# A change to a kernel

A Trainium2 kernel in raw Bass. Each change is traced through the code before it is run; then its result is given, and at the end why.

## The inputs

From the reference program:

~~~python
D_MODEL = 1024
BATCH = 1
SEQ = 256
DEPTH = 2
GRID_W = 64
CTX_LEN = 256
D_MIX = D_MODEL
D_LRU = D_MIX // 2
D_CONV = D_MIX - D_LRU
LRU_HEADS = 8
LRU_HEAD_DIM = D_LRU // LRU_HEADS
LRU_CONV_W = 4
LRU_CONV_PAD = (2, 1)
LRU_C = 8.0
CONF_CONV_W = 31
CONF_CONV_PAD = ((CONF_CONV_W - 1) // 2, (CONF_CONV_W - 1) // 2)
D_IN = 2 * D_LRU + 2 * D_CONV
D_FF = 2816
N_EXPERTS = 8
TOP_K = 2
N_DENSE = (DEPTH + 1) // 2
N_MOE = DEPTH // 2
N_MOD = 6
EPS = 1e-6
kernel_name = "hybrid_rglru_conformer_moe_dit"
~~~

The reference program's inputs, by name, type and shape:

~~~text
x: float32 [1, 256, 1024]
c: float32 [1, 1024]
ctx: float32 [1, 256, 1024]
c_ctx: float32 [1024]
w_mod: float32 [2, 1024, 6144]
b_mod: float32 [2, 6144]
norm1_g: float32 [2, 1024]
norm2_g: float32 [2, 1024]
w_in: float32 [2, 1024, 2048]
w_out: float32 [2, 1024, 1024]
lru_conv_w: float32 [2, 4, 512]
lru_conv_b: float32 [2, 512]
lru_wa: float32 [2, 2, 8, 64, 64]
lru_ba: float32 [2, 2, 512]
lru_wx: float32 [2, 2, 8, 64, 64]
lru_bx: float32 [2, 2, 512]
lru_lambda: float32 [2, 2, 512]
conf_dw_w: float32 [2, 31, 512]
conf_dw_b: float32 [2, 512]
conf_ln_g: float32 [2, 512]
conf_ln_b: float32 [2, 512]
ffn_w1: float32 [1, 1024, 2816]
ffn_w3: float32 [1, 1024, 2816]
ffn_w2: float32 [1, 2816, 1024]
moe_router: float32 [1, 1024, 8]
moe_w1: float32 [1, 8, 1024, 2816]
moe_w3: float32 [1, 8, 1024, 2816]
moe_w2: float32 [1, 8, 2816, 1024]
final_g: float32 [1024]
~~~

## The kernel

This version passes the check below. Parts that the changes do not touch are left out, as marked.

~~~python
import numpy as np
import concourse.bass as bass
from concourse import mybir
from concourse.alu_op_type import AluOpType as ALU
F32 = mybir.dt.float32
F32R = mybir.dt.float32r
I32 = mybir.dt.int32
U32 = mybir.dt.uint32
ACT = mybir.ActivationFunctionType
AX = mybir.AxisListType
P = 128
D = 1024
KD = D // P
S = 256
C = 256
T = S + C
DL = 512
# ... lines 18 to 23 stand in the diff
DFF = 2816
NE = 8
NMOD = 6
DEPTH = 2
EPS = 1e-6
UC = 256
UW = KD * UC
CAP = 128
FAR = 1000.0
GW = 2 * PAD + C
RW = RPL + RPR + C
K_ID, K_UP, K_ONE, K_IOTA, K_IOTA8, K_COMB, K_W = 0, 128, 256, 384, 512, 520, 522
# ... lines 36 to 42 stand in the diff
MORE = (2 * S - 1) // (CAP + 1)
ITEMS = NE + MORE
CREDIT = 9
def weight_units():
    units = [("ad", 0, q) for q in range(8)]
    for i in range(8):
        units += [("win", 0, i), ("ad", 0, 8 + 2 * i), ("ad", 0, 9 + 2 * i)]
    units += [("wout", 0, i) for i in range(4)]
    ffn, j = [], 0
    for g, n in enumerate(FFN_GROUPS):
        for _ in range(n):
# ... lines 54 to 63 left out
UNITS = weight_units()
# ... lines 65 to 76 left out
MM_BANKS = 4
def dit_kernel(nc, x, c, ctx, c_ctx, w_mod, b_mod, norm1_g, norm2_g, w_in, w_out,
# ... lines 79 to 84 left out
    def sb(name, shape, dt=F32, at=None):
        size = int(np.prod(shape[1:])) * 4
        size = (size + 31) // 32 * 32
        off = place["at"] if at is None else at
        if at is None:
            place["at"] += size
        assert off + size <= 229368, (name, off + size)
        t = nc.alloc_sbuf_tensor_at(name, [P] + list(shape[1:]), dt, offset=off)
        return t, off, off + size
    K, _, _ = sb("shape_consts", [P, K_W])
    eps, _, _ = sb("eps", [P, 1])
    fg, _, _ = sb("final_g_t", [P, KD])
    mt = [sb(f"mod_t{l}", [P, NMOD * KD, 2])[0] for l in range(DEPTH)]
    amp, _, _ = sb("norm_scale", [P, KD, 2])
    n_items_t, _, _ = sb("n_items", [P, 1], I32)
    item_e, _, _ = sb("item_expert", [P, ITEMS + 1], I32)
    rt, _, _ = sb("router", [P, KD, NE])
    spn, _, _ = sb("decay_rate", [P, DEPTH, 2, 8])
    sp_t, _, _ = sb("softplus_tmp", [P, 4, 8])
    zeros, _, _ = sb("zeros", [P, UC], F32R)
    xT, xT_at, _ = sb("x_t", [P, 2, KD, C])
    raw = [sb(f"raw{s}", [P, UW])[0] for s in range(RING)]
    wh = [sb(f"w_hi{s}", [P, UW], F32R)[0] for s in range(RING)]
    wl = [sb(f"w_lo{s}", [P, UW], F32R)[0] for s in range(RING)]
# ... lines 109 to 118 stand in the diff
    sv, _, _ = sb("silu_c", [P, 2 * KD])
    experts_at = place["at"]
    hH, hH_at, _ = sb("h_hi", [P, KD, T], F32R)
    hL, _, _ = sb("h_lo", [P, KD, T], F32R)
    bdw, _, _ = sb("block_diag", [P, KL, 2, 2, P])
# ... lines 124 to 136 stand in the diff
    gt, _, e_ = sb("g_prod", [P, 2, T], at=nb_at)
    prow, _, e_ = sb("param_rows", [P, 2 * DEPTH + 1, P], at=mix_at)
    xrow, _, e_ = sb("x_rows", [P, 4, D], at=e_)
    pos, _, e_ = sb("pos_t", [P, KD, S], at=e_)
    esg, _, e_ = sb("e_silu", [P, UC], at=scratch)
    egH, _, e_ = sb("e_g_hi", [P, UC], F32R, at=e_)
    egL, _, e_ = sb("e_g_lo", [P, UC], F32R, at=e_)
    yH, _, e_ = sb("y_hi", [P, 2, 512], F32R, at=e_)
    yL, _, e_ = sb("y_lo", [P, 2, 512], F32R, at=e_)
    e_ = max(e_, par_end)
    pick, _, e_ = sb("pick", [P, 2, CAP], F32R, at=e_)
    pickT, _, e_ = sb("pick_t", [P, S], F32R, at=e_)
    tab, _, e_ = sb("slot_table", [P, 2, 2, ITEMS + 1], at=e_)
    cur, _, e_ = sb("slot_now", [P, 2, 2, 1], at=e_)
    cs, _, e_ = sb("slot_weight", [P, 1], at=e_)
    assert e_ >= par_end
    for s in range(RING, RING2):
        t, _, e_ = sb(f"raw{s}", [P, UW], at=e_)
        raw.append(t)
        t, _, e_ = sb(f"w_hi{s}", [P, UW], F32R, at=e_)
        wh.append(t)
        t, _, e_ = sb(f"w_lo{s}", [P, UW], F32R, at=e_)
        wl.append(t)
    ftH, _, _ = sb("f_tok_hi", [P, 2, D], F32R, at=xT_at)
    orow, _, _ = sb("out_rows", [P, 2, D], at=e_)
    ftL, _, e_ = sb("f_tok_lo", [P, 2, D], F32R, at=e_)
    xe_at = e_
    xeH, _, e_ = sb("xe_hi", [P, KD, CAP], F32R, at=e_)
    xeL, _, e_ = sb("xe_lo", [P, KD, CAP], F32R, at=e_)
    fT, _, e3 = sb("f_t", [P, KD, S], at=xe_at)
    lg, _, e3 = sb("logits", [P, 2, NE], at=e3)
    pr, _, e3 = sb("probs", [P, 2, NE], at=e3)
    top, _, e3 = sb("top8", [P, 2, 8], at=e3)
    tix, _, e3 = sb("top8_index", [P, 2, 8], U32, at=e3)
    tif, _, e3 = sb("top8_index_f", [P, 2, 8], at=e3)
    oh, _, e3 = sb("one_hots", [P, 2, 2, NE], at=e3)
    mask, _, e3 = sb("mask", [P, 2, NE], at=e3)
    col, _, e3 = sb("route_cols", [P, 2, 8], at=e3)
    over, _, e3 = sb("overflow", [P, 2, NE], at=e3)
    sel, _, e3 = sb("selected", [P, 2, NE], at=e3)
    onesf, _, e3 = sb("ones8", [P, NE], at=e3)
    item_f, _, e3 = sb("item_expert_f", [P, ITEMS + 1], at=e3)
    num_f, _, e3 = sb("n_items_f", [P, 1], at=e3)
    assert e3 <= 229368
# ... lines 181 to 190 stand in the diff
        e_hi e_lo e_used e_silu e_prod g_tr e_gH e_gL y_mm y_hi y_lo comb_mm acc_done
        pick_done gather_mm pick_mm pickT_done cs_done xe_hi xe_lo fin_tr fin_out pad_zero bd_zero""".split()
    sem = {n: nc.alloc_semaphore(n) for n in names}
    unit_full = [nc.alloc_semaphore(f"unit_full{s}") for s in range(RING)]
    e_full = [nc.alloc_semaphore(f"e_full{s}") for s in range(RING2)]
    def inc(ins, name, n=1):
        return ins.then_inc(sem[name], n)
    def split3(hi_l, lo_l, hi_r, lo_r):
        return ((hi_l, hi_r), (hi_l, lo_r), (lo_l, hi_r))
    def layer_par(l, row, n=1):
        return par[:, 2 * l, row:row + n]
    def tap(l, t, c_):
        return par[:, 2 * l + 1, t * KL + c_:t * KL + c_ + 1]
    def side(l, kind):
        return 0 if l == 0 or kind == "rec" else 1
    def cols(full):
# ... lines 207 to 213 stand in the diff
            n += 1
            MM[(kind, a, i if kind == "ad" else 2 * i + h)] = n
        USED.append(n)
    AT = {unit: u for u, unit in enumerate(UNITS)}
    RES = {("wout", 0): 0, ("f2", 0): KD, ("f2", 1): 2 * KD, ("f2", 2): 3 * KD, ("wout", 1): 4 * KD,
           (0, 2): KD, (1, 1): 4 * KD, (1, 2): 5 * KD}
    HL = {("norm", 0, 1): KD, ("mix", 0): 2 * KD, ("norm", 0, 2): 3 * KD, ("norm", 1, 1): 4 * KD, ("mix", 1): 5 * KD}
    ROOT = {(0, 1): 1, ("mix", 0): 1, ("ln", 0): 2 + 2 * KL, (0, 2): 3 + 2 * KL, (1, 1): 4 + 2 * KL, ("mix", 1): 4 + 2 * KL,
            ("ln", 1): 5 + 4 * KL, (1, 2): 6 + 4 * KL, "final": 7 + 4 * KL}
    LN_STEPS = 2 * KL + 1
    DECAY_ALL = 3 * DEPTH
    ROUTE_MASKS = 7 + 12 * 2
    ROUTE_ALL = ROUTE_MASKS + 2 * 2 + 5 + MORE * (3 + 5 * 2) + 1
    def unit_src(kind, a, i):
# ... lines 228 to 234 stand in the diff
            w = ffn_w1 if kind == "f1" else ffn_w3
            return w[0, :, i * UC:(i + 1) * UC].rearrange("(k p) n -> p k n", p=P)
        r0 = sum(FFN_GROUPS[:a]) * UC
        r1 = r0 + FFN_GROUPS[a] * UC
        return ffn_w2[0, r0:r1, i * UC:(i + 1) * UC].rearrange("(k p) n -> p k n", p=P)
    def unit_k(kind, a):
        return 2 * FFN_GROUPS[a] if kind == "f2" else KD
    PARAM_DMAS = 11 * DEPTH + DEPTH + 3
    ROW_PARTS = [(2 * l, R_END) for l in range(DEPTH)] + [(2 * l + 1, TAPS * KL) for l in range(DEPTH)] + [(4, R_MEND)]
    block = nc.Block()
    with block:
        @block.sync
        def _(sp):
# ... lines 248 to 255 left out
            def load(x, t, kind, j, e):
# ... lines 257 to 260 left out
                if kind == "w2":
                    src = w[0, bass.ds(e, 1), f, :].rearrange("a (k p) n -> p (a k) n", p=P)
                    dst = raw[s][:, :].rearrange("p (k n) -> p k n", k=2)
                else:
                    src = w[0, bass.ds(e, 1), :, f].rearrange("a (k p) n -> p (a k) n", p=P)
                    dst = raw[s][:, :].rearrange("p (k n) -> p k n", k=KD)
                sp.dma_start(dst, src).then_inc(e_full[s], 16)
# ... lines 268 to 292 left out
        def _(pool):
# ... lines 294 to 297 left out
            def load_block_diag(l):
                for kind, w in enumerate((lru_wa, lru_wx)):
                    for d in range(2):
                        for odd in range(2):
                            src = w[l, d, odd:NH:2, :, :].rearrange("c i j -> i c j")
                            dst = bdw[DH * odd:DH * (odd + 1), :, d, kind, DH * odd:DH * (odd + 1)]
                            inc(pool.dma_start(dst, src), "bd_in", 16)
            pool.wait_ge(sem["bd_zero"], 1)
            load_block_diag(0)
            counts = {"low": 0}
            def low(dst, hi, k):
                pool.wait_ge(sem["hH_done"], counts["low"] + 1)
                inc(nc.gpsimd.tensor_tensor(dst, h32[:, counts["low"] % 2, k], hi.bitcast(F32), ALU.subtract), "hL_done")
                counts["low"] += 1
# ... lines 312 to 331 stand in the diff
                        pool.wait_ge(sem["gH_done"], j + 1)
                        s = j % KD
# ... lines 334 to 336 left out
        def _(act):
            def copy(dst, src, scale=1.0):
                return nc.scalar.activation(dst, src, ACT.Copy, scale=scale)
            def rows(tile, at, src):
                n = src.shape[0]
                inc(act.dma_start(prow[at:at + n, tile, :], src), "params_in", 16)
# ... lines 343 to 372 left out
            act.wait_ge(sem["decay_done"], 2)
            for l in range(DEPTH):
                inc(nc.scalar.activation(sp_t[:, 2 + l, :], sp_t[:, l, :], ACT.Exp, scale=-1.0), "decay_exp")
            def hi(u):
# ... lines 377 to 379 left out
                if u >= RING:
                    act.wait_ge(sem["mm_done"], USED[u - RING])
# ... lines 382 to 390 left out
            def round_h(dst, n_sel):
                act.wait_ge(sem["h32_done"], cnt["h32"] + 1)
                inc(copy(dst, h32[:, cnt["h32"] % 2, n_sel]), "hH_done")
                cnt["h32"] += 1
            def norm(l, which, full):
# ... lines 396 to 403 left out
                inc(nc.scalar.activation(r_, bank[B_ST][:, 0:n], ACT.Sqrt, scale=1.0 / D, bias=eps[:, 0:1]), "root_done")
                if (l, which) != (1, 2):
                    for k in range(KD):
                        round_h(hH[:, k, cols(full)], cols(full))
            def row_out(l, q):
                n = l * 24 + q
# ... lines 410 to 444 stand in the diff
                squares([((cv[:, c_, :, :] if full == 0 else cv[:, c_, 1, :]), w) for c_ in range(KL)])
                act.wait_ge(sem["sum_mm"], cnt["sq"])
                inc(nc.scalar.activation(rstd[:, 0:w], bank[B_ST][:, 0:w], ACT.Sqrt, scale=1.0 / DL, bias=eps[:, 0:1]), "root_done")
                for c_ in range(KL):
                    act.wait_ge(sem["ln_step"], LN_STEPS * l + KL + 1 + c_ + 1)
                    k = cnt["h32"]
                    act.wait_ge(sem["hL_done"], k - 1)
                    src = cv[:, c_, :, :] if full == 0 else cv[:, c_, 1, :]
                    inc(nc.scalar.activation(h32[:, k % 2, n], src, ACT.Silu, scale=layer_par(l, R_LNG + c_),
                                             bias=layer_par(l, R_LNB + c_)), "h32_done")
                    round_h(hH[:, KL + c_, n], n)
            hi(0)
            hi(1)
            for u, (kind, a, i) in enumerate(UNITS):
                if u + 2 < NU:
# ... lines 460 to 486 stand in the diff
                        act.wait_ge(sem["mm_done"], MM[("f1", a if kind == "f3" else 0, j)])
                        if j >= 4:
                            act.wait_ge(sem["g_prod"], j - 3)
                        inc(nc.scalar.activation(sg[:, j % 4, :], bank[h][:, :], ACT.Silu), "silu_out")
                    for h in range(2):
                        j = 2 * i + h
                        act.wait_ge(sem["g_prod"], j + 1)
                        if j % KD == 0 and j:
                            act.wait_ge(sem["mm_done"], MM[("f2", j // KD - 1, 7)])
                        inc(copy(gH[:, j % KD, :], gt[:, j % 2, :]), "gH_done")
# ... lines 497 to 565 left out
        def _(dve):
            V = nc.vector
            state = dict(step=0, h32=0, cv=0, rs=0)
            def step(ins):
                inc(ins, "dve_step")
                state["step"] += 1
                dve.wait_ge(sem["dve_step"], state["step"])
            for k in range(KD):
# ... lines 574 to 576 left out
                b_ = bank[k % 4]
# ... lines 578 to 589 left out
            for l in range(DEPTH):
                dve.wait_ge(sem["decay_exp"], l + 1)
                z, z2, p_ = sp_t[:, l, :], spn[:, l, 0, :], spn[:, l, 1, :]
                v_ = sp_t[:, 2 + l, :]
# ... lines 594 to 604 left out
                inc(V.tensor_scalar(spn[:, l, 0, :], z, -LRU_C, None, ALU.mult), "decay_done")
                inc(V.tensor_scalar(spn[:, l, 1, :], z, LRU_C, None, ALU.mult), "decay_done")
# ... lines 607 to 618 left out
            def norm(l, which, full):
                n = T if full == 0 else C
                sh, sc = (0, KD) if which == 1 else (3 * KD, 4 * KD)
                g_ = layer_par(l, R_N1 if which == 1 else R_N2, KD)
# ... lines 623 to 631 left out
                dve.wait_ge(sem["root_done"], ROOT[(l, which)])
                step(V.reciprocal(rstd[:, 0:n], rstd[:, 0:n]))
                for k in range(KD):
                    src = xT[:, :, k, :] if full == 0 else xT[:, 1, k, :]
                    r_ = rstd[:, 0:n].rearrange("p (s n) -> p s n", s=2) if full == 0 else rstd[:, 0:n]
                    t_ = norm_t[:, 0:n].rearrange("p (s n) -> p s n", s=2) if full == 0 else norm_t[:, 0:n]
                    if k:
                        dve.wait_ge(sem["fT_done" if (l, which) == (1, 2) else "h32_done"], k if (l, which) == (1, 2) else state["h32"])
                    step(V.tensor_tensor(t_, src, r_, ALU.mult))
                    if (l, which) == (1, 2):
                        inc(V.tensor_scalar(fT[:, k, :], norm_t[:, 0:n], amp[:, k, 0:1], mt[l][:, sh + k, 0:1], ALU.mult, ALU.add), "fT_done")
                        continue
                    m_ = state["h32"]
                    if m_ >= 2:
                        dve.wait_ge(sem["hL_done"], m_ - 1)
                    if full == 0:
# ... lines 648 to 705 stand in the diff
                    return cv[:, c_, :, :] if full == 0 else cv[:, c_, 1, :]
                def two(ap):
                    return ap.rearrange("p (s n) -> p s n", s=2) if full == 0 else ap
                for c_ in range(KL):
                    inc(V.scalar_tensor_tensor(sel(c_), two(bank[B_ST][:, 0:w]), -1.0 / DL, sel(c_), ALU.mult, ALU.add), "ln_step")
                dve.wait_ge(sem["root_done"], ROOT[("ln", l)])
# ... lines 712 to 715 left out
                state["h32"] += KL
            def residual(l, k, b_, full, gate):
# ... lines 718 to 720 left out
                inc(V.scalar_tensor_tensor(xT[:, 1, k, :], lat, mt[l][:, gate + k, 0:1], xT[:, 1, k, :], ALU.mult, ALU.add), "res_done")
            lo(0)
            lo(1)
            conv_at = 0
            for u, (kind, a, i) in enumerate(UNITS):
                if u + 2 < NU:
                    lo(u + 2)
                if kind == "win" and i == 0:
                    norm(a, 1, 0)
                    conv_at = 0
                    inc(V.memset(glu[:, :, :, 0:PAD], 0.0), "pad_zero")
# ... lines 732 to 739 stand in the diff
                    full = side(a, "x")
# ... lines 741 to 756 stand in the diff
                    for h in range(2):
                        k = 2 * i + h
# ... lines 759 to 762 left out
                        dve.wait_ge(sem["mm_done"], MM[("wout", a, k)])
                        residual(a, k, bank[k % MM_BANKS], full, 2 * KD)
                if kind == "f3":
                    for h in range(2):
                        j = 2 * i + h
                        dve.wait_ge(sem["mm_done"], MM[("f3", a, j)])
# ... lines 769 to 772 left out
                if kind == "f2":
                    for h in range(2):
                        k = 2 * i + h
                        dve.wait_ge(sem["mm_done"], MM[("f2", a, k)])
# ... lines 777 to 786 stand in the diff
            def rstep(ins):
                inc(ins, "route_step")
# ... lines 789 to 869 left out
            C_BANKS = (B_C, B_G, B_G + 1, B_C)
            def accumulate(x, f):
                dve.wait_ge(sem["comb_mm"], x * 4 + f + 1)
                b_ = bank[C_BANKS[f]]
# ... lines 874 to 918 left out
            dve.wait_ge(sem["root_done"], ROOT["final"])
# ... lines 920 to 924 left out
        def _(pe):
            mm = nc.tensor.matmul
# ... lines 927 to 944 left out
            def transpose_rows():
                while pending:
                    l, q = pending.pop()
                    n = l * 24 + q
                    pe.wait_ge(sem["row_out"], n + 1)
                    if n == 24:
                        pe.wait_ge(sem["mod_ready"], 4)
                    for h in range(2):
                        o_ = (2 * q + h) * 2
# ... lines 954 to 957 left out
            def sums(n, count, w):
                for k in range(count):
                    pe.wait_ge(sem["sq_done"], st["sq"] + 1)
                    inc(mm(bank[B_ST][:, 0:n], w, sq[:, st["sq"] % 2, 0:n], start=(k == 0), stop=(k == count - 1)), "sum_mm")
                    st["sq"] += 1
            def chunk(dst, u, k_n, h, rH, rL, sel):
                s = u % RING
                n = 0
                for k in range(k_n):
                    w_ = slice(k * UC + h * P, k * UC + (h + 1) * P)
                    for l_, r_ in split3(wh[s], wl[s], rH, rL):
# ... lines 969 to 989 stand in the diff
                inc(last, "ln_mm")
# ... lines 991 to 997 stand in the diff
                    sums(T, KD, ones)
                    pe.wait_ge(sem["hL_done"], HL[("norm", a, 1)])
                if kind == "wout" and i == 0:
                    transpose_rows()
                    mix(a)
                if kind == "f1" and i == 0:
                    sums(T, KD, ones)
                    pe.wait_ge(sem["hL_done"], HL[("norm", 0, 2)])
                pe.wait_ge(sem["lo_done"], u + 1)
# ... lines 1007 to 1015 stand in the diff
                                      stop=(k == KD - 1 and w_ is wl[s]))
                    inc(last, "mm_done")
                elif kind == "win":
                    full = side(a, "rec" if win_kind(i) == "rec" else "x")
# ... lines 1020 to 1035 stand in the diff
                        inc(last, "mm_done")
                elif kind in ("f1", "f3"):
                    for h in range(2):
# ... lines 1039 to 1043 left out
                        last = chunk(bank[(0 if kind == "f1" else 2) + h][:, :], u, KD, h, hH, hL, slice(0, T))
                        inc(last, "mm_done")
                elif kind == "f2":
                    for h in range(2):
                        k_ = 2 * i + h
                        if k_ == 0:
                            pe.wait_ge(sem["gL_done"], 2 * sum(FFN_GROUPS[:a + 1]))
                        if k_ < 2:
                            pe.wait_ge(sem["silu_out"], 2 * sum(FFN_GROUPS[:a + 1]))
                        if k_ >= MM_BANKS:
                            pe.wait_ge(sem["res_done"], RES[("f2", a)] + k_ - MM_BANKS + 1)
                        last = chunk(bank[k_ % MM_BANKS][:, :], u, 2 * FFN_GROUPS[a], h, gH, gL, slice(0, T))
                        inc(last, "mm_done")
# ... lines 1057 to 1062 stand in the diff
            for t in range(2):
                tok = slice(t * P, (t + 1) * P)
                for k in range(KD):
                    last = mm(bank[0][:, t * NE:(t + 1) * NE], fT[:, k, tok], rt[:, k, :], start=(k == 0), stop=(k == KD - 1))
# ... lines 1067 to 1102 left out
            def e_up(x, t, kind, j):
                s = slot(kind, j)
                pe.wait_ge(sem["e_lo"], x * EUNITS + t * 6 + order(kind, j) + 1 + CREDIT)
                m_ = 0
                h = ("w1", "w3").index(kind)
                dst = bank[B_H + j % 2][:, h * UC:(h + 1) * UC]
# ... lines 1109 to 1150 left out
            C_BANKS = (B_C, B_G, B_G + 1, B_C)
# ... lines 1152 to 1226 left out
~~~

## The check

Each version is built for the chip and then run in the instruction-level simulator with its race detector on. The run must end, and the outputs must be finite and agree with the reference within bounds. A version can fail by a data race, a semaphore race, a deadlock, NaN or inf, wrong values, a read of memory that it has not written, or a refusal by the build. The simulator fills memory that was never written with NaN and refuses most reads of bytes that still belong to an earlier tile.

## Change 1, to the kernel above

~~~diff
--- before.py
+++ after.py
@@ -18,6 +18,10 @@
 KL = DL // P
 NH, DH = 8, 64
 TAPS, PAD = 31, 15
+POOL_CHUNK, DVE_CHUNKS, PE_CHUNK = 0, (1, 2), 3
+DIAGS = 4
+PE_TAPS = 5
+WIN_BANKS = 3
 RTAPS, RPL, RPR = 4, 2, 1
 LRU_C = 8.0
 DIN = 4 * DL
@@ -36,7 +40,9 @@
 R_BMOD, R_N1, R_N2, R_CW, R_CB, R_BA, R_BX, R_LAM, R_DWB, R_LNG, R_LNB, R_END = (
     0, 48, 56, 64, 80, 84, 92, 100, 108, 112, 116, 120)
 R_C, R_CC, R_FG, R_MEND = 0, 8, 16, 24
-WIN_COLS = [1536, 1792, 1024, 1280, 0, 256, 512, 768]
+WIN_BASE = {"rec": 0, "gelu": DL, "values": 2 * DL, "gates": 3 * DL}
+WIN = [("gates", 0), ("values", 0), ("rec", 0), ("gates", 1), ("values", 1), ("rec", 1), ("gelu", 0), ("gelu", 1)]
+LRU_AT = {3: 0, 4: 1, 6: 2, 7: 3}
 FFN_GROUPS = [4, 4, 3]
 NCH = DFF // UC
 EUNITS = 3 * NCH
@@ -109,10 +115,12 @@
     scratch = place["at"]
     gate_r, nb_at, _ = sb("decay_a", [P, 2, T])
     root, _, _ = sb("root", [P, 2, T])
-    h32, _, _ = sb("h32", [P, 2, T])
+    h32, h32_at, _ = sb("h32", [P, 2, T])
+    assert DIAGS * P + 2 * C <= 2 * T
     sq, _, _ = sb("squares", [P, 2, T], at=nb_at)
     rstd, _, _ = sb("rstd", [P, T], at=nb_at + 4096)
     norm_t, _, _ = sb("norm_tmp", [P, T], at=nb_at + 6144)
+    diag, _, _ = sb("tap_diags", [P, DIAGS, P], at=h32_at)
     par, _, par_end = sb("params_t", [P, 2 * DEPTH + 1, P])
     mrow, _, _ = sb("mod_rows", [P, 2, UC])
     smat, _, _ = sb("silu_c_cols", [P, KD, P], F32R)
@@ -124,13 +132,13 @@
     mix_at = place["at"]
     glu, _, _ = sb("glu_pad", [P, KL, 2, GW])
     cv, _, _ = sb("conv_out", [P, KL, 2, C])
-    rpad, rpad_at, _ = sb("rec_pad", [P, KL, 2, RW])
+    rpad, _, _ = sb("rec_pad", [P, 2, 2, RW])
     rc, _, _ = sb("rec_conv", [P, KL, T])
     gg, _, _ = sb("gelu_gate", [P, KL, T])
     yy, _, _ = sb("scan_sum", [P, KL, T])
-    rg, _, _ = sb("rec_gate", [P, 2, T], at=rpad_at)
-    ig, _, _ = sb("in_gate", [P, 2, T], at=rpad_at + 4096)
-    assert 2 * RW * KL * 4 >= 8192
+    pv, _, _ = sb("pool_product", [P, 2, C], at=h32_at + DIAGS * P * 4)
+    rg, _, _ = sb("rec_gate", [P, 2, T])
+    ig, _, _ = sb("in_gate", [P, 2, T])
     gH, _, e_ = sb("g_hi", [P, KD, T], F32R, at=mix_at)
     gL, _, e_ = sb("g_lo", [P, KD, T], F32R, at=e_)
     sg, _, e_ = sb("silu_out", [P, 4, T], at=e_)
@@ -181,10 +189,11 @@
     bank = [nc.alloc_psum_tensor(f"bank{b}", [P, 512], F32) for b in range(8)]
     B_H, B_T, B_Y, B_G, B_C = 0, 2, 3, 5, 7
     B_ROW, B_MT, B_ST = 4, 6, 7
+    B_GATE = (5, B_ST)
     names = """consts_in params_in x_in bd_in x_out params_t x_tr x_ready params_ready silu_ready cols_ready
         memset_done hi_done lo_done row_out mt_mm mod_ready decay_done decay_exp
         sq_done sum_mm root_done norm_step h32_done hH_done hL_done
-        mm_done gates_done glu_done rec_done gelu_done rconv_done conv_step
+        mm_done gates_done glu_done rec_done gelu_done rconv_done conv_step pool_conv pe_conv diag_done pe_conv_out
         bd_mm sig_done act_step dve_step ig_done root_in scan_done lru_done ln_mm ln_step ln_act
         res_done silu_out g_prod gH_done gL_done fT_done
         router_in logits_mm route_step route_exp pos_mm items_done tok_tr tokH tokL
@@ -207,7 +216,20 @@
         return slice(0, T) if full == 0 else slice(C, T)
     NU = len(UNITS)
     def win_kind(i):
-        return ("gates", "values", "rec", "gelu")[i // 2]
+        return WIN[i][0]
+    def win_chunk(t):
+        return 2 * WIN[t // 2][1] + t % 2
+    def win_col(i):
+        return WIN_BASE[WIN[i][0]] + WIN[i][1] * UC
+    def pe_taps(u):
+        for l in range(DEPTH):
+            n = u - AT[("win", l, 6)]
+            if n >= 0 and u < AT[("wout", l, 0)]:
+                return l, min(n * PE_TAPS, TAPS), min((n + 1) * PE_TAPS, TAPS)
+        return None
+    def lru_rest(u):
+        if u and UNITS[u - 1][0] == "win":
+            return LRU_AT.get(UNITS[u - 1][2])
     MM, USED, n = {}, [], 0
     for kind, a, i in UNITS:
         for h in range(1 if kind == "ad" else 2):
@@ -228,7 +250,7 @@
         if kind == "ad":
             return w_mod[a, :, i * UC:(i + 1) * UC].rearrange("(k p) n -> p k n", p=P)
         if kind == "win":
-            return w_in[a, :, WIN_COLS[i]:WIN_COLS[i] + UC].rearrange("(k p) n -> p k n", p=P)
+            return w_in[a, :, win_col(i):win_col(i) + UC].rearrange("(k p) n -> p k n", p=P)
         if kind == "wout":
             return w_out[a, :, i * UC:(i + 1) * UC].rearrange("(k p) n -> p k n", p=P)
         if kind in ("f1", "f3"):
@@ -312,20 +334,42 @@
             def norm_low(full):
                 for k in range(KD):
                     low(hL[:, k, cols(full)], hH[:, k, cols(full)], cols(full))
+            def conv(l):
+                full = side(l, "x")
+                c_ = POOL_CHUNK
+                o_ = cv[:, c_, :, :] if full == 0 else cv[:, c_, 1, :]
+                v_ = pv[:, :, :] if full == 0 else pv[:, 1, :]
+                pool.wait_ge(sem["hL_done"], counts["low"])
+                pool.wait_ge(sem["glu_done"], KL * l + c_ + 1)
+                pool.wait_ge(sem["pad_zero"], 4 * (l + 1))
+                for t in range(TAPS):
+                    done = l * (2 * TAPS - 1) + 2 * t
+                    g_ = glu[:, c_, :, t:t + C] if full == 0 else glu[:, c_, 1, t:t + C]
+                    if t == 0:
+                        inc(nc.gpsimd.tensor_scalar(o_, g_, tap(l, t, c_), layer_par(l, R_DWB + c_), ALU.mult, ALU.add), "pool_conv")
+                    else:
+                        pool.wait_ge(sem["pool_conv"], done - 1)
+                        inc(nc.gpsimd.tensor_scalar(v_, g_, tap(l, t, c_), None, ALU.mult), "pool_conv")
+                        pool.wait_ge(sem["pool_conv"], done)
+                        inc(nc.gpsimd.tensor_tensor(o_, o_, v_, ALU.add), "pool_conv")
+            def diagonals(l):
+                for t in range(TAPS):
+                    n = l * TAPS + t
+                    if t < DIAGS:
+                        pool.wait_ge(sem["hL_done"], counts["low"])
+                    else:
+                        pool.wait_ge(sem["pe_conv"], n - DIAGS + 1)
+                    inc(nc.gpsimd.tensor_scalar(diag[:, t % DIAGS, :], K[:, K_ID:K_ID + P], tap(l, t, PE_CHUNK), None, ALU.mult), "diag_done")
             norm_low(0)
             for l in range(DEPTH):
                 full = side(l, "x")
-                for c_ in range(KL):
-                    for d in range(2):
-                        n = (l * KL + c_) * 2 + d
-                        pool.wait_ge(sem["sig_done"], 4 * (l * KL + c_) + 4)
-                        inc(nc.gpsimd.tensor_tensor(ig[:, d, :], ig[:, d, :], rc[:, c_, :], ALU.mult), "ig_done")
-                    low(hL[:, c_, cols(full)], hH[:, c_, cols(full)], cols(full))
+                conv(l)
+                diagonals(l)
                 if l == 0:
                     pool.wait_ge(sem["bd_mm"], 4 * KL)
                     load_block_diag(1)
-                for c_ in range(KL):
-                    low(hL[:, KL + c_, cols(full)], hH[:, KL + c_, cols(full)], cols(full))
+                for k in range(KD):
+                    low(hL[:, k, cols(full)], hH[:, k, cols(full)], cols(full))
                 if l == 0:
                     norm_low(0)
                     for j in range(2 * sum(FFN_GROUPS)):
@@ -410,35 +454,37 @@
                 act.wait_ge(sem["mm_done"], MM[("ad", l, q)])
                 if n >= 2:
                     act.wait_ge(sem["mt_mm"], n - 1)
-                inc(copy(mrow[0:4, n % 2, :], bank[B_ROW + n % 2][0:4, 0:UC]), "row_out")
+                inc(copy(mrow[0:4, n % 2, :], bank[B_ROW][0:4, 0:UC]), "row_out")
+            def gate_sigmoids(l, c_, kd):
+                g_ = l * KL + c_
+                if g_ > 0:
+                    act.wait_ge(sem["scan_done" if kd else "root_in"], 2 * g_)
+                for d in range(2):
+                    act.wait_ge(sem["bd_mm"], 4 * g_ + 2 * kd + d + 1)
+                    b_ = layer_par(l, (R_BA, R_BX)[kd] + d * KL + c_)
+                    inc(nc.scalar.activation((rg, ig)[kd][:, d, :], bank[B_GATE[d]][:, :], ACT.Sigmoid, bias=b_), "sig_done")
+            def decays(l, c_):
+                g_ = l * KL + c_
+                act.wait_ge(sem["decay_done"], DECAY_ALL)
+                act.wait_ge(sem["sig_done"], 4 * g_ + 2)
+                for d in range(2):
+                    inc(nc.scalar.activation(gate_r[:, d, :], rg[:, d, :], ACT.Exp,
+                                             scale=spn[:, l, 0, d * KL + c_:d * KL + c_ + 1]), "act_step")
+                act.wait_ge(sem["act_step"], 6 * g_ + 2)
+                for d in range(2):
+                    inc(nc.scalar.activation(rg[:, d, :], rg[:, d, :], ACT.Tanh,
+                                             scale=spn[:, l, 1, d * KL + c_:d * KL + c_ + 1]), "act_step")
+                if g_ > 0:
+                    act.wait_ge(sem["lru_done"], g_)
+                for d in range(2):
+                    inc(nc.scalar.activation(root[:, d, :], gate_r[:, d, :], ACT.Square), "act_step")
+                for d in range(2):
+                    act.wait_ge(sem["root_in"], 2 * g_ + d + 1)
+                    inc(nc.scalar.activation(root[:, d, :], root[:, d, :], ACT.Sqrt), "root_done")
             def mix(l):
                 full = side(l, "x")
                 n = cols(full)
                 for c_ in range(KL):
-                    g_ = l * KL + c_
-                    act.wait_ge(sem["decay_done"], DECAY_ALL)
-                    act.wait_ge(sem["rconv_done"], RTAPS * KL * (l + 1))
-                    for kd in range(2):
-                        for d in range(2):
-                            act.wait_ge(sem["bd_mm"], 4 * g_ + 2 * kd + d + 1)
-                            if kd == 0 and d == 0 and g_ > 0:
-                                act.wait_ge(sem["scan_done"], 2 * g_)
-                            dst = (rg, ig)[kd][:, d, :]
-                            b_ = layer_par(l, (R_BA, R_BX)[kd] + d * KL + c_)
-                            inc(nc.scalar.activation(dst, bank[2 * kd + d][:, :], ACT.Sigmoid, bias=b_), "sig_done")
-                    act.wait_ge(sem["sig_done"], 4 * g_ + 4)
-                    for d in range(2):
-                        inc(nc.scalar.activation(gate_r[:, d, :], rg[:, d, :], ACT.Exp,
-                                                 scale=spn[:, l, 0, d * KL + c_:d * KL + c_ + 1]), "act_step")
-                    act.wait_ge(sem["act_step"], 6 * g_ + 2)
-                    for d in range(2):
-                        inc(nc.scalar.activation(rg[:, d, :], rg[:, d, :], ACT.Tanh,
-                                                 scale=spn[:, l, 1, d * KL + c_:d * KL + c_ + 1]), "act_step")
-                    for d in range(2):
-                        inc(nc.scalar.activation(root[:, d, :], gate_r[:, d, :], ACT.Square), "act_step")
-                    for d in range(2):
-                        act.wait_ge(sem["root_in"], 2 * g_ + d + 1)
-                        inc(nc.scalar.activation(root[:, d, :], root[:, d, :], ACT.Sqrt), "root_done")
                     round_h(hH[:, c_, n], n)
                 w = T if full == 0 else C
                 act.wait_ge(sem["ln_step"], LN_STEPS * l + KL)
@@ -460,27 +506,36 @@
                     hi(u + 2)
                 if kind == "win" and i == 0:
                     norm(a, 1, 0)
+                if lru_rest(u) is not None:
+                    gate_sigmoids(UNITS[u - 1][1], lru_rest(u), 1)
+                    decays(UNITS[u - 1][1], lru_rest(u))
                 if kind == "wout" and i == 0:
                     mix(a)
                 if kind == "f1" and i == 0:
                     norm(0, 2, 0)
                 if kind == "ad":
                     row_out(a, i)
+                if kind == "win" and win_kind(i) == "values" and i in LRU_AT:
+                    gate_sigmoids(a, LRU_AT[i], 0)
                 if kind == "win" and win_kind(i) != "values":
                     full = side(a, "rec" if win_kind(i) == "rec" else "x")
                     n = T if full == 0 else C
                     for h in range(2):
                         t = 2 * i + h
-                        c_ = t % KL
+                        c_ = win_chunk(t)
                         act.wait_ge(sem["mm_done"], MM[("win", a, t)])
-                        b_ = bank[t % MM_BANKS][:, 0:n]
+                        b_ = bank[t % WIN_BANKS][:, 0:n]
                         if win_kind(i) == "gates":
                             dst = cv[:, c_, :, :] if full == 0 else cv[:, c_, 1, :]
                             inc(nc.scalar.activation(dst, b_, ACT.Sigmoid), "gates_done")
                         elif win_kind(i) == "rec":
-                            inc(copy(rpad[:, c_, :, RPL:RPL + C], b_.rearrange("p (s n) -> p s n", s=2)), "rec_done")
+                            if c_ >= 2:
+                                act.wait_ge(sem["rconv_done"], RTAPS * (KL * a + 2))
+                            inc(copy(rpad[:, c_ % 2, :, RPL:RPL + C], b_.rearrange("p (s n) -> p s n", s=2)), "rec_done")
                         else:
                             inc(nc.scalar.activation(gg[:, c_, cols(full)], b_, ACT.Gelu_apprx_tanh), "gelu_done")
+                        if h == 0 and i in LRU_AT:
+                            gate_sigmoids(a, LRU_AT[i], 0)
                 if kind == "f3":
                     for h in range(2):
                         j = 2 * i + h
@@ -648,58 +703,73 @@
                         step(V.tensor_scalar(h32[:, m_ % 2, 0:C], norm_t[:, 0:C], amp[:, k, 1:2], mt[l][:, sh + k, 1:2], ALU.mult, ALU.add))
                         inc(V.tensor_scalar(h32[:, m_ % 2, C:T], norm_t[:, C:T], amp[:, k, 0:1], mt[l][:, sh + k, 0:1], ALU.mult, ALU.add), "h32_done")
                     state["h32"] += 1
-            CONV = [(t, c_) for t in range(TAPS) for c_ in range(KL)]
+            CONV = [(t, c_) for c_ in DVE_CHUNKS for t in range(TAPS)]
             def conv(l, a, b):
                 full = side(l, "x")
                 for m_ in range(a, min(b, len(CONV))):
                     t, c_ = CONV[m_]
                     base = l * len(CONV)
+                    if t == 0:
+                        dve.wait_ge(sem["glu_done"], KL * l + c_ + 1)
                     g_ = glu[:, c_, :, t:t + C] if full == 0 else glu[:, c_, 1, t:t + C]
                     o_ = cv[:, c_, :, :] if full == 0 else cv[:, c_, 1, :]
                     if t == 0:
                         inc(V.tensor_scalar(o_, g_, tap(l, t, c_), layer_par(l, R_DWB + c_), ALU.mult, ALU.add), "conv_step")
                     else:
-                        dve.wait_ge(sem["conv_step"], base + m_ - KL + 1)
+                        dve.wait_ge(sem["conv_step"], base + m_)
                         inc(V.scalar_tensor_tensor(o_, g_, tap(l, t, c_), o_, ALU.mult, ALU.add), "conv_step")
-            def mix(l, conv_at):
-                full = side(l, "x")
-                n = cols(full)
-                dve.wait_ge(sem["rec_done"], KL * (l + 1))
+            def rec_conv(l, pair):
+                dve.wait_ge(sem["rec_done"], KL * l + 2 * pair + 2)
                 dve.wait_ge(sem["pad_zero"], 4 * (l + 1))
                 for t in range(RTAPS):
-                    for c_ in range(KL):
-                        m_ = RTAPS * KL * l + t * KL + c_
-                        src = rpad[:, c_, :, t:t + C]
+                    for h in range(2):
+                        c_ = 2 * pair + h
+                        src = rpad[:, h, :, t:t + C]
                         dst = rc[:, c_, :].rearrange("p (s n) -> p s n", s=2)
                         w_ = layer_par(l, R_CW + t * KL + c_)
                         if t == 0:
                             inc(V.tensor_scalar(dst, src, w_, layer_par(l, R_CB + c_), ALU.mult, ALU.add), "rconv_done")
                         else:
-                            dve.wait_ge(sem["rconv_done"], m_ - KL + 1)
+                            dve.wait_ge(sem["rconv_done"], RTAPS * (KL * l + 2 * pair) + 2 * (t - 1) + h + 1)
                             inc(V.scalar_tensor_tensor(dst, src, w_, dst, ALU.mult, ALU.add), "rconv_done")
-                per = (len(CONV) - conv_at + KL - 1) // KL
+            def recurrence(l, c_):
+                n = cols(side(l, "x"))
+                g_ = l * KL + c_
+                for d in range(2):
+                    dve.wait_ge(sem["sig_done"], 4 * g_ + 3 + d)
+                    inc(V.tensor_tensor(ig[:, d, :], ig[:, d, :], rc[:, c_, :], ALU.mult), "ig_done")
+                for d in range(2):
+                    dve.wait_ge(sem["act_step"], 6 * g_ + 5 + d)
+                    inc(V.scalar_tensor_tensor(root[:, d, :], root[:, d, :], 1.0, rg[:, d, :], ALU.add, ALU.mult), "root_in")
+                for d in range(2):
+                    dve.wait_ge(sem["root_done"], ROOT[("mix", l)] + 2 * c_ + d + 1)
+                    dve.wait_ge(sem["ig_done"], 2 * g_ + d + 1)
+                    step(V.tensor_tensor(ig[:, d, :], ig[:, d, :], root[:, d, :], ALU.mult))
+                inc(V.tensor_tensor_scan(yy[:, c_, :], gate_r[:, 0, :], ig[:, 0, :], 0.0, ALU.mult, ALU.add), "scan_done")
+                step(V.tensor_tensor_scan(root[:, 1, 0:C][:, ::-1], gate_r[:, 1, 0:C][:, ::-1], ig[:, 1, 0:C][:, ::-1], 0.0, ALU.mult, ALU.add))
+                inc(V.tensor_tensor_scan(root[:, 1, C:T][:, ::-1], gate_r[:, 1, C:T][:, ::-1], ig[:, 1, C:T][:, ::-1], root[:, 1, 0:1], ALU.mult, ALU.add), "scan_done")
+                dve.wait_ge(sem["scan_done"], 2 * g_ + 2)
+                inc(V.tensor_tensor(yy[:, c_, n], yy[:, c_, n], root[:, 1, n], ALU.add), "lru_done")
+            def mix(l, conv_at):
+                full = side(l, "x")
+                n = cols(full)
+                dve.wait_ge(sem["lru_done"], KL * (l + 1))
+                dve.wait_ge(sem["pe_conv"], TAPS * (l + 1))
+                dve.wait_ge(sem["pool_conv"], (l + 1) * (2 * TAPS - 1))
+                o_ = cv[:, PE_CHUNK, :, :] if full == 0 else cv[:, PE_CHUNK, 1, :]
+                b_ = bank[WIN_BANKS][:, :].rearrange("p (s n) -> p s n", s=2) if full == 0 else bank[WIN_BANKS][:, 0:C]
+                inc(V.tensor_scalar(o_, b_, layer_par(l, R_DWB + PE_CHUNK), None, ALU.add), "pe_conv_out")
                 for c_ in range(KL):
-                    g_ = l * KL + c_
-                    conv(l, conv_at + per * c_, conv_at + per * (c_ + 1))
-                    for d in range(2):
-                        dve.wait_ge(sem["act_step"], 6 * g_ + 6)
-                        inc(V.scalar_tensor_tensor(root[:, d, :], root[:, d, :], 1.0, rg[:, d, :], ALU.add, ALU.mult), "root_in")
-                    for d in range(2):
-                        dve.wait_ge(sem["root_done"], ROOT[("mix", l)] + 2 * c_ + d + 1)
-                        dve.wait_ge(sem["ig_done"], 2 * g_ + d + 1)
-                        step(V.tensor_tensor(ig[:, d, :], ig[:, d, :], root[:, d, :], ALU.mult))
-                    inc(V.tensor_tensor_scan(yy[:, c_, :], gate_r[:, 0, :], ig[:, 0, :], 0.0, ALU.mult, ALU.add), "scan_done")
-                    step(V.tensor_tensor_scan(root[:, 1, 0:C][:, ::-1], gate_r[:, 1, 0:C][:, ::-1], ig[:, 1, 0:C][:, ::-1], 0.0, ALU.mult, ALU.add))
-                    inc(V.tensor_tensor_scan(root[:, 1, C:T][:, ::-1], gate_r[:, 1, C:T][:, ::-1], ig[:, 1, C:T][:, ::-1], root[:, 1, 0:1], ALU.mult, ALU.add), "scan_done")
-                    dve.wait_ge(sem["scan_done"], 2 * g_ + 2)
-                    step(V.tensor_tensor(yy[:, c_, n], yy[:, c_, n], root[:, 1, n], ALU.add))
                     m_ = state["h32"]
                     if m_ >= 2:
                         dve.wait_ge(sem["hL_done"], m_ - 1)
                     dve.wait_ge(sem["gelu_done"], KL * l + c_ + 1)
                     inc(V.tensor_tensor(h32[:, m_ % 2, n], yy[:, c_, n], gg[:, c_, n], ALU.mult), "h32_done")
                     state["h32"] += 1
+                conv(l, conv_at, len(CONV))
                 dve.wait_ge(sem["conv_step"], (l + 1) * len(CONV))
+                dve.wait_ge(sem["pool_conv"], (l + 1) * (2 * TAPS - 1))
+                dve.wait_ge(sem["pe_conv_out"], l + 1)
                 dve.wait_ge(sem["ln_mm"], l + 1)
                 w = T if full == 0 else C
                 def sel(c_):
@@ -732,8 +802,12 @@
                     inc(V.memset(glu[:, :, :, PAD + C:GW], 0.0), "pad_zero")
                     inc(V.memset(rpad[:, :, :, 0:RPL], 0.0), "pad_zero")
                     inc(V.memset(rpad[:, :, :, RPL + C:RW], 0.0), "pad_zero")
+                if lru_rest(u) is not None:
+                    recurrence(UNITS[u - 1][1], lru_rest(u))
                 if kind == "wout" and i == 0:
                     mix(a, conv_at)
+                if u and UNITS[u - 1][0] == "win" and win_kind(UNITS[u - 1][2]) == "rec":
+                    rec_conv(UNITS[u - 1][1], WIN[UNITS[u - 1][2]][1])
                 if kind == "f1" and i == 0:
                     norm(0, 2, 0)
                 if kind == "win" and win_kind(i) == "values":
@@ -741,16 +815,15 @@
                     n = T if full == 0 else C
                     for h in range(2):
                         t = 2 * i + h
-                        c_ = t % KL
+                        c_ = win_chunk(t)
                         dve.wait_ge(sem["mm_done"], MM[("win", a, t)])
                         dve.wait_ge(sem["gates_done"], KL * a + c_ + 1)
-                        b_ = bank[t % MM_BANKS][:, 0:n]
+                        b_ = bank[t % WIN_BANKS][:, 0:n]
                         if full == 0:
                             inc(V.tensor_tensor(glu[:, c_, :, PAD:PAD + C], b_.rearrange("p (s n) -> p s n", s=2), cv[:, c_, :, :], ALU.mult), "glu_done")
                         else:
                             inc(V.tensor_tensor(glu[:, c_, 1, PAD:PAD + C], b_, cv[:, c_, 1, :], ALU.mult), "glu_done")
-                    if i == 3:
-                        dve.wait_ge(sem["glu_done"], KL * (a + 1))
+                    if i == 1:
                         dve.wait_ge(sem["pad_zero"], 4 * (a + 1))
                 if kind == "wout":
                     full = side(a, "x")
@@ -777,10 +850,12 @@
                         residual(0, k, bank[k % MM_BANKS], 0, 5 * KD)
                 if kind == "ad" and a == 1 and i == 23:
                     mods(1, 2)
-                for lay, more in ((0, 4), (1, 8)):
-                    if AT[("win", lay, 3)] < u < AT[("wout", lay, 0)]:
-                        conv(lay, conv_at, conv_at + more)
-                        conv_at += more
+                for lay, more in ((0, 4), (1, 10)):
+                    if AT[("win", lay, 1)] < u < AT[("wout", lay, 0)]:
+                        most = len(CONV) // 2 if u < AT[("win", lay, 4)] else len(CONV)
+                        to = min(conv_at + more, most)
+                        conv(lay, conv_at, to)
+                        conv_at = max(conv_at, to)
             inc(V.memset(col[:, 0, 6:7], 0.0), "e_lo", CREDIT)
             norm(1, 2, 1)
             rs = {"n": 0}
@@ -969,21 +1044,30 @@
                         last = mm(dst, l_[:, w_], r_[:, k, sel], start=(n == 0), stop=(n == 3 * k_n - 1))
                         n += 1
                 return last
+            def gate_map(l, c_, kd):
+                g_ = l * KL + c_
+                pe.wait_ge(sem["rconv_done"], RTAPS * (KL * l + c_ // 2 * 2 + 2))
+                pe.wait_ge(sem["bd_in"], 16 * 8 * (l + 1))
+                for d in range(2):
+                    m_ = 4 * g_ + 2 * kd + d
+                    if m_ >= 2:
+                        pe.wait_ge(sem["sig_done"], m_ - 1)
+                    inc(mm(bank[B_GATE[d]][:, :], bdw[:, c_, d, kd, :], rc[:, c_, :], start=True, stop=True), "bd_mm")
+            def conv(l, a, b):
+                full = side(l, "x")
+                for t in range(a, b):
+                    pe.wait_ge(sem["diag_done"], l * TAPS + t + 1)
+                    dst = bank[WIN_BANKS][:, :].rearrange("p (s n) -> p s n", s=2) if full == 0 else bank[WIN_BANKS][:, 0:C]
+                    src = glu[:, PE_CHUNK, :, t:t + C] if full == 0 else glu[:, PE_CHUNK, 1, t:t + C]
+                    inc(mm(dst, diag[:, t % DIAGS, :], src, start=(t == 0), stop=(t == TAPS - 1)), "pe_conv")
             def mix(l):
                 full = side(l, "x")
                 w = T if full == 0 else C
-                pe.wait_ge(sem["gelu_done"], KL * (l + 1))
-                for c_ in range(KL):
-                    g_ = l * KL + c_
-                    pe.wait_ge(sem["rconv_done"], RTAPS * KL * l + (RTAPS - 1) * KL + c_ + 1)
-                    pe.wait_ge(sem["bd_in"], 16 * 8 * (l + 1))
-                    for kd in range(2):
-                        for d in range(2):
-                            b_ = 2 * kd + d
-                            if c_:
-                                pe.wait_ge(sem["sig_done"], 4 * (g_ - 1) + b_ + 1)
-                            inc(mm(bank[b_][:, :], bdw[:, c_, d, kd, :], rc[:, c_, :], start=True, stop=True), "bd_mm")
-                pe.wait_ge(sem["conv_step"], (l + 1) * TAPS * KL)
+                conv(l, pe_taps(AT[("wout", l, 0)] - 1)[2], TAPS)
+                pe.wait_ge(sem["sig_done"], 4 * KL * (l + 1))
+                pe.wait_ge(sem["conv_step"], (l + 1) * TAPS * len(DVE_CHUNKS))
+                pe.wait_ge(sem["pool_conv"], (l + 1) * (2 * TAPS - 1))
+                pe.wait_ge(sem["pe_conv_out"], l + 1)
                 for c_ in range(KL):
                     last = mm(bank[B_ST][:, 0:w], ones, cv[:, c_, :, :] if full == 0 else cv[:, c_, 1, :],
                               start=(c_ == 0), stop=(c_ == KL - 1))
@@ -991,7 +1075,6 @@
                 pe.wait_ge(sem["ln_step"], LN_STEPS * l + KL)
                 sums(w, KL, ones)
                 pe.wait_ge(sem["hL_done"], HL[("mix", l)])
-                pe.wait_ge(sem["sig_done"], 4 * KL * (l + 1))
             for u, (kind, a, i) in enumerate(UNITS):
                 if kind == "win" and i == 0:
                     transpose_rows()
@@ -1007,9 +1090,9 @@
                 s = u % RING
                 if kind == "ad":
                     n = a * 24 + i
-                    if n >= 2:
-                        pe.wait_ge(sem["row_out"], n - 1)
-                    b_ = bank[B_ROW + n % 2][:, 0:UC]
+                    if n >= 1:
+                        pe.wait_ge(sem["row_out"], n)
+                    b_ = bank[B_ROW][:, 0:UC]
                     for k in range(KD):
                         for w_ in (wh[s], wl[s]):
                             last = mm(b_, smat[:, k, :], w_[:, k * UC:(k + 1) * UC], start=(k == 0 and w_ is wh[s]),
@@ -1020,16 +1103,21 @@
                     w = T if full == 0 else C
                     for h in range(2):
                         t = 2 * i + h
-                        if t >= MM_BANKS:
-                            free = {"gates": "gates_done", "values": "glu_done", "rec": "rec_done"}[win_kind((t - 4) // 2)]
-                            pe.wait_ge(sem[free], KL * a + t % KL + 1)
-                        last = chunk(bank[t % MM_BANKS][:, 0:w], u, KD, h, hH, hL, cols(full))
+                        if t >= WIN_BANKS:
+                            free = {"gates": "gates_done", "values": "glu_done", "rec": "rec_done", "gelu": "gelu_done"}
+                            last_t = t - WIN_BANKS
+                            pe.wait_ge(sem[free[win_kind(last_t // 2)]], KL * a + win_chunk(last_t) + 1)
+                        last = chunk(bank[t % WIN_BANKS][:, 0:w], u, KD, h, hH, hL, cols(full))
                         inc(last, "mm_done")
+                        if i in LRU_AT:
+                            gate_map(a, LRU_AT[i], h)
                 elif kind == "wout":
                     full = side(a, "x")
                     w = T if full == 0 else C
                     for h in range(2):
                         k_ = 2 * i + h
+                        if k_ == 0:
+                            pe.wait_ge(sem["gelu_done"], KL * (a + 1))
                         if k_ >= MM_BANKS:
                             pe.wait_ge(sem["res_done"], RES[("wout", a)] + k_ - MM_BANKS + 1)
                         last = chunk(bank[k_ % MM_BANKS][:, 0:w], u, KD, h, hH, hL, cols(full))
@@ -1057,6 +1145,8 @@
                 transpose_rows()
                 if kind == "ad":
                     pending.append((a, i))
+                if pe_taps(u):
+                    conv(*pe_taps(u))
             sums(S, KD, ones)
             pe.wait_ge(sem["fT_done"], KD)
             pe.wait_ge(sem["router_in"], 16)
~~~

### Trace

1. Hunks in order.
- Constants: POOL_CHUNK 0, DVE_CHUNKS (1,2), PE_CHUNK 3, DIAGS, PE_TAPS, WIN_BANKS = 3; WIN order and LRU_AT.
- SBUF: `diag` and `pv` on h32; `rpad` halved; `rg`, `ig` given their own space.
- PSUM: B_GATE = (5, 7); `ad` keeps only bank 4.
- Semaphores: pool_conv, pe_conv, diag_done, pe_conv_out.
- Helpers: win_chunk, win_col, pe_taps, lru_rest.
- Pool: chunk 0 convolution and tap diagonals.
- ACT: sigmoids and decays move into the win units.
- DVE: recurrence and rec_conv split out; convolution of chunks 1 and 2.
- PE: gate_map, chunk 3 convolution in bank 3, new bank waits.

2. Space. `rpad` falls from 8288 to 2·2·259·4 = 4144 (padded 4160); rg and ig add 8192, so growth is 4064 bytes. The printed allocations excluding the rings come to 137312 after the change. A ring slot is 24576; the old total of 133248 with four would be 231552, above 229368, so RING is at most 3 and the new sum at most 211040 plus a start offset that is left out. The margin is about 18 KB before that start offset. `diag` is 4·128·4 = 2048 and `pv` 2048: together exactly the 4096 of h32.

3. Is the column map kept? gates 3·512 = 1536 and 1792, values 1024 and 1280, rec 0 and 256, gelu 512 and 768: the same columns, permuted consistently through `win_chunk`.

4. Win banks, t%3. t=3 waits gates_done 1 (t=0, chunk 0). t=6 waits glu_done 2 (t=3). t=7 waits rec_done 1. t=9 waits gates_done 3 (t=6, chunk 2). t=12 waits glu_done 4 (t=9). t=15 waits gelu_done 1 (t=12). Each names the previous reader of the same bank. Readers of t=13..15 are covered at wout by `pe.wait_ge(sem["gelu_done"], KL * (a + 1))`, which replaces the wait removed from mix.

5. Bank 3 holds an open group while win, ad and gate matmuls run. The Trainium skill's PSUM page limits what a start clears to the output's bank and quadrants; the others go to banks 0-2, 4, 5, 6 and 7. DVE reads bank 3 after pe_conv reaches 31(l+1), and PE waits pe_conv_out before wout reaches k_=3. Tap counts: layer 0 has win 6, ad, ad, win 7, ad, ad, so 30 taps, and mix runs 30..31. In layer 1 any taps left likewise start from `pe_taps(...)[2]`. All 31 occur once.

6. Does PE read glu chunk 3 before it exists? There is no glu_done wait in `conv`. The first call is after win 6, whose t=12 waited glu_done 4(a+1). Padding comes through diag_done, since Pool waited pad_zero first. Both orders hold.

7. Gate banks: m = 4g+2kd+d waits sig_done m−1, the sigmoid of m−2, same bank by parity. sig_done runs kd0 d0, d1, kd1 d0, d1 for each chunk, because kd1 is issued at the unit after the chunk's win and before the next chunk's kd0. Bank 7 goes back to the layer-norm sums after `sig_done, 4 * KL * (l + 1)`.

8. rg, ig, gate_r, root. For c=1: rg write waits root_in 2 (DVE has read rg); ig write waits scan_done 2; gate_r is written after that same wait; root Square waits lru_done 1. DVE waits act_step 6g+5+d, the d-th Square, after both Tanh on the FIFO ACT queue. Sqrt waits root_in per d. ROOT["mix"] bases still match, eight per layer.

9. rpad slots. Chunks 2 and 3 overwrite 0 and 1 after rconv_done 4(4a+2): 8 in layer 0, 24 in layer 1, which is all of pair 0. rec_conv's internal wait, base+2(t−1)+h+1, is the previous tap of the same chunk. gate_map for c=0,1 needs 8, for c=2,3 needs 16. The ACT wait on every rconv_done is removed; it guarded rg lying over rpad, and rg has its own bytes now.

10. Pool convolution, layer 0: t=0 gives 1; t=1 waits 1, makes 2, waits 2, makes 3; t=30 waits 59, waits 60, makes 61. Layer 1 starts at 61. Both pv reuse and the running sum are covered. cv chunk 0 was last read by the glu product, covered by glu_done. Operands are SBUF only, so the no-PSUM rule for GpSimd holds.

11. Diagonals: t=4 waits pe_conv 1, t=30 waits 27: the earlier reader of the slot. h32 hazard: diag and pv are written after hL_done reaches the Pool's own count, which follows hH_done and h32_done. DVE's mix reuses h32 after pe_conv 31(l+1) and pool_conv 61(l+1). The alias is closed both ways.

12. DVE convolution: CONV has 62 entries. Each tap after t=0 waits base+m_. Before win 4 it stops at 31; chunk 2's t=0 waits glu_done 4l+3. Layer 0 gets 4 a unit and reaches 62; mix takes whatever layer 1 leaves. PE's ln sums wait 62(l+1), pool_conv and pe_conv_out. In the layer norm DVE reads cv chunk 3 only after its own pe_conv_out wait.

13. hH overwrite: the old ACT mix followed bd_mm, thus all win matmuls. Now round_h waits h32_done, and DVE produces it after the last PE tap, which follows every win chunk in PE order. Pool's hL follows hH_done.

14. Could consecutive win units in layer 1 hang? Win 4: ACT does kd1 of c=0 (bd_mm already issued), decays(0) waits root_in; DVE runs recurrence(0) before its values; PE's kd0 of c=1 waits sig 19, 20, supplied by that ACT kd1. Win 6: PE kd0 of c=2 waits rconv_done 32; DVE runs pair 1 at the start of win 6, after ACT's rec of win 5. Win 7: PE waits sig 27, 28, given by ACT at the start of win 7. At wout 0, ACT and DVE finish c=3 before mix. No cycle appears.

15. Pool then waits bd_mm 16 in layer 0, reached in win 7, before low. DVE's third h32 waits for Pool's first low, which needs ACT round_h; ACT is already in mix. PE waiting conv_step blocks none of these.

16. ad with one bank: PE ad n waits row_out n; ACT writes it after ad n−1's matmul and mt_mm n−2, whose transpose is at latest in PE's unit ad n−1. ACT's recurrence work before it, such as at ad 14, depends on PE's win 3 only. The interleaving of layer 1's ad units is left out, but row n−1 needs no PE unit from ad n on.

17. fp32 diagonals times glu in fp32 give the same convolution; the bias is added once per chunk (t=0 or pe_conv_out). The backward scan and sums are unchanged in form.

18. The riskiest new access is diag and pv over h32, closed by `dve.wait_ge(sem["pe_conv"], TAPS * (l + 1))` and the pool_conv wait after it. No fault was found on any traced schedule; what is left is in unprinted lines. The forecast is a pass.

Verdict before the run: it passes the check (chance of passing: 84 in 100).

### Result

The version passed the check.

## Why change 1 passed

A near version was refused by the build:

~~~text
ValueError: I-571: Engine Pool is invalid for TensorScalarPtr instruction. Must be DVE. A scalar_tensor_tensor runs only on the Vector engine (DVE), and the compiler refuses the program. Use nc.vector.scalar_tensor_tensor
  line 1274, in kernel: dit_kernel(nc, *args)
  line 303, in dit_kernel: @block.gpsimd
  line 344, in _: conv(l, c_ // 2)
  line 338, in conv: inc(nc.gpsimd.scalar_tensor_tensor(o_, g_, tap(l, t, c_), o_, ALU.mult, ALU.add), "pool_conv")
~~~

From that version to this one (the hunks that bear on the fault; 9 others are left out):

~~~diff
--- before.py
+++ after.py
@@ -133,4 +137,5 @@
     gg, _, _ = sb("gelu_gate", [P, KL, T])
     yy, _, _ = sb("scan_sum", [P, KL, T])
+    pv, _, _ = sb("pool_product", [P, 2, C], at=h32_at + DIAGS * P * 4)
     rg, _, _ = sb("rec_gate", [P, 2, T])
     ig, _, _ = sb("in_gate", [P, 2, T])
@@ -324,27 +335,35 @@
                 for k in range(KD):
                     low(hL[:, k, cols(full)], hH[:, k, cols(full)], cols(full))
-            def conv(l, n):
+            def conv(l):
                 full = side(l, "x")
-                c_ = POOL_CHUNKS[n]
+                c_ = POOL_CHUNK
                 o_ = cv[:, c_, :, :] if full == 0 else cv[:, c_, 1, :]
+                v_ = pv[:, :, :] if full == 0 else pv[:, 1, :]
+                pool.wait_ge(sem["hL_done"], counts["low"])
                 pool.wait_ge(sem["glu_done"], KL * l + c_ + 1)
                 pool.wait_ge(sem["pad_zero"], 4 * (l + 1))
                 for t in range(TAPS):
+                    done = l * (2 * TAPS - 1) + 2 * t
                     g_ = glu[:, c_, :, t:t + C] if full == 0 else glu[:, c_, 1, t:t + C]
                     if t == 0:
                         inc(nc.gpsimd.tensor_scalar(o_, g_, tap(l, t, c_), layer_par(l, R_DWB + c_), ALU.mult, ALU.add), "pool_conv")
                     else:
-                        pool.wait_ge(sem["pool_conv"], (2 * l + n) * TAPS + t)
-                        inc(nc.gpsimd.scalar_tensor_tensor(o_, g_, tap(l, t, c_), o_, ALU.mult, ALU.add), "pool_conv")
+                        pool.wait_ge(sem["pool_conv"], done - 1)
+                        inc(nc.gpsimd.tensor_scalar(v_, g_, tap(l, t, c_), None, ALU.mult), "pool_conv")
+                        pool.wait_ge(sem["pool_conv"], done)
+                        inc(nc.gpsimd.tensor_tensor(o_, o_, v_, ALU.add), "pool_conv")
+            def diagonals(l):
+                for t in range(TAPS):
+                    n = l * TAPS + t
+                    if t < DIAGS:
+                        pool.wait_ge(sem["hL_done"], counts["low"])
+                    else:
+                        pool.wait_ge(sem["pe_conv"], n - DIAGS + 1)
+                    inc(nc.gpsimd.tensor_scalar(diag[:, t % DIAGS, :], K[:, K_ID:K_ID + P], tap(l, t, PE_CHUNK), None, ALU.mult), "diag_done")
             norm_low(0)
             for l in range(DEPTH):
                 full = side(l, "x")
-                for c_ in range(KL):
-                    if c_ % 2 == 0:
-                        conv(l, c_ // 2)
-                    for d in range(2):
-                        n = (l * KL + c_) * 2 + d
-                        pool.wait_ge(sem["sig_done"], 4 * (l * KL + c_) + 4)
-                        inc(nc.gpsimd.tensor_tensor(ig[:, d, :], ig[:, d, :], rc[:, c_, :], ALU.mult), "ig_done")
+                conv(l)
+                diagonals(l)
                 if l == 0:
                     pool.wait_ge(sem["bd_mm"], 4 * KL)
@@ -733,4 +755,9 @@
                 n = cols(full)
                 dve.wait_ge(sem["lru_done"], KL * (l + 1))
+                dve.wait_ge(sem["pe_conv"], TAPS * (l + 1))
+                dve.wait_ge(sem["pool_conv"], (l + 1) * (2 * TAPS - 1))
+                o_ = cv[:, PE_CHUNK, :, :] if full == 0 else cv[:, PE_CHUNK, 1, :]
+                b_ = bank[WIN_BANKS][:, :].rearrange("p (s n) -> p s n", s=2) if full == 0 else bank[WIN_BANKS][:, 0:C]
+                inc(V.tensor_scalar(o_, b_, layer_par(l, R_DWB + PE_CHUNK), None, ALU.add), "pe_conv_out")
                 for c_ in range(KL):
                     m_ = state["h32"]
@@ -742,5 +769,6 @@
                 conv(l, conv_at, len(CONV))
                 dve.wait_ge(sem["conv_step"], (l + 1) * len(CONV))
-                dve.wait_ge(sem["pool_conv"], (l + 1) * TAPS * len(POOL_CHUNKS))
+                dve.wait_ge(sem["pool_conv"], (l + 1) * (2 * TAPS - 1))
+                dve.wait_ge(sem["pe_conv_out"], l + 1)
                 dve.wait_ge(sem["ln_mm"], l + 1)
                 w = T if full == 0 else C
@@ -1026,10 +1054,19 @@
                         pe.wait_ge(sem["sig_done"], m_ - 1)
                     inc(mm(bank[B_GATE[d]][:, :], bdw[:, c_, d, kd, :], rc[:, c_, :], start=True, stop=True), "bd_mm")
+            def conv(l, a, b):
+                full = side(l, "x")
+                for t in range(a, b):
+                    pe.wait_ge(sem["diag_done"], l * TAPS + t + 1)
+                    dst = bank[WIN_BANKS][:, :].rearrange("p (s n) -> p s n", s=2) if full == 0 else bank[WIN_BANKS][:, 0:C]
+                    src = glu[:, PE_CHUNK, :, t:t + C] if full == 0 else glu[:, PE_CHUNK, 1, t:t + C]
+                    inc(mm(dst, diag[:, t % DIAGS, :], src, start=(t == 0), stop=(t == TAPS - 1)), "pe_conv")
             def mix(l):
                 full = side(l, "x")
                 w = T if full == 0 else C
+                conv(l, pe_taps(AT[("wout", l, 0)] - 1)[2], TAPS)
                 pe.wait_ge(sem["sig_done"], 4 * KL * (l + 1))
                 pe.wait_ge(sem["conv_step"], (l + 1) * TAPS * len(DVE_CHUNKS))
-                pe.wait_ge(sem["pool_conv"], (l + 1) * TAPS * len(POOL_CHUNKS))
+                pe.wait_ge(sem["pool_conv"], (l + 1) * (2 * TAPS - 1))
+                pe.wait_ge(sem["pe_conv_out"], l + 1)
                 for c_ in range(KL):
                     last = mm(bank[B_ST][:, 0:w], ones, cv[:, c_, :, :] if full == 0 else cv[:, c_, 1, :],
~~~

The easiest break is the Pool convolution. A tap is a multiply and add into a running sum, and the obvious single instruction is not available on that engine.

The near version wrote `nc.gpsimd.scalar_tensor_tensor(o_, g_, tap(l, t, c_), o_, ALU.mult, ALU.add)`. The builder refused it: "A scalar_tensor_tensor runs only on the Vector engine (DVE)". That rule comes from the message. The message settles the build only; no chip run is shown.

This version splits the tap into `nc.gpsimd.tensor_scalar(v_, g_, tap(l, t, c_), None, ALU.mult)` and `nc.gpsimd.tensor_tensor(o_, o_, v_, ALU.add)`. The build accepted both.

The split needs `pv` and more waits. Tap 1 waits for 1, raises the count to 2, waits for 2, raises it to 3. Tap 30 ends at 61, which is `2 * TAPS - 1`, the total that DVE and PE wait for. `pv` lies in `h32`, so Pool first waits `pool.wait_ge(sem["hL_done"], counts["low"])`, and DVE waits for `pool_conv` and `pe_conv` before it writes `h32` again.

The trace in hindsight. The forecast was right. Steps 10 and 11 decide it: the two-instruction tap with its counts 1, 2, 3 to 59, 60, 61, and the alias of `diag` and `pv` on `h32`, both recounted as correct.

Step 10 closes Pool legality with "Operands are SBUF only", which covers memory but not the operation; the rule in the near version's message was not tested there. The pass shows that the builder accepts the Pool forms used.

Steps 2, 14 and 16 lean partly on left-out lines: the ring count and start offset, and layer 1's unit order. For this build and simulator run the pass settles those doubts.

To carry over. When elementwise work moves to Pool, check each operation as well as its operands' memory: `scalar_tensor_tensor` is refused there. If it is split in two, recount the semaphore totals and guard the added temporary.
